# A change to a kernel

A Trainium2 kernel in Tile. Each change is traced through the code before it is run; then its result is given, and at the end why.

## The inputs

From the reference program:

~~~python
D_MODEL = 1024
BATCH = 1
SEQ = 2048
DEPTH = 1
N_MEM = 256
CONV_WIDTH = D_MODEL // 2
CONV_KERNEL = 31
RET_WIDTH = D_MODEL - CONV_WIDTH
RET_HEADS = 4
RET_HEAD_DIM = RET_WIDTH // RET_HEADS
RET_CHUNK = 128
ROPE_BASE = 10000.0
IN_COLS = 2 * CONV_WIDTH + 4 * RET_WIDTH
SPLITS = (CONV_WIDTH, 2 * CONV_WIDTH, 2 * CONV_WIDTH + RET_WIDTH,
          2 * CONV_WIDTH + 2 * RET_WIDTH, 2 * CONV_WIDTH + 3 * RET_WIDTH)
XATTN_HEADS = 4
XATTN_HEAD_DIM = D_MODEL // XATTN_HEADS
D_FF = 4 * D_MODEL
LN_EPS = 1e-5
DN_ALPHA = (2.0 * DEPTH) ** 0.25
DN_BETA = (8.0 * DEPTH) ** -0.25
kernel_name = "deepnorm_conformer_retention_hybrid"
_first_inputs = setup_inputs
_narrow_inputs = setup_inputs
~~~

The reference program's inputs, by name, type and shape:

~~~text
x: float32 [1, 2048, 1024]
mem: float32 [1, 256, 1024]
w_in: float32 [1, 1024, 3072]
conv_w: float32 [1, 31, 512]
conv_b: float32 [1, 512]
conv_ln_g: float32 [1, 512]
conv_ln_b: float32 [1, 512]
ret_gn_g: float32 [1, 512]
ret_gn_b: float32 [1, 512]
w_out: float32 [1, 1024, 1024]
ln1_g: float32 [1, 1024]
ln1_b: float32 [1, 1024]
w_xq: float32 [1, 1024, 1024]
w_xk: float32 [1, 1024, 1024]
w_xv: float32 [1, 1024, 1024]
w_xo: float32 [1, 1024, 1024]
ln2_g: float32 [1, 1024]
ln2_b: float32 [1, 1024]
w_up: float32 [1, 1024, 4096]
w_down: float32 [1, 4096, 1024]
ln3_g: float32 [1, 1024]
ln3_b: float32 [1, 1024]
~~~

## The kernel

This version passes the check below.

~~~python
import math
from contextlib import ExitStack
import numpy as np
import concourse.bass as bass
import concourse.tile as tile
from concourse import mybir
from concourse.masks import make_identity
from concourse._compat import with_exitstack
F32 = mybir.dt.float32
F32R = mybir.dt.float32r
AF = mybir.ActivationFunctionType
ALU = mybir.AluOpType
PSUM = bass.MemoryType.PSUM
P = 128
D = 1024
S = 2048
KT = D // P
T = 1024
NH = S // T
CW = 512
TAPS = 31
HEADS = 4
HD = 128
NMEM = 256
XH = 4
DFF = 4096
FT = DFF // P
NF = FT // 2
DEEP = 4
EPS = 1e-5
ALPHA = 2.0 ** 0.25
BUFS = {"V": 3, "W": 1, "X": 16, "Ya": 10, "Yb": 6, "Z": 8, "R": 4, "B": 2, "Ha": 2, "Hb": 3, "Hc": 3}
@with_exitstack
def hybrid_layer(ctx: ExitStack, tc: tile.TileContext, a: dict, out: bass.AP):
    nc = tc.nc
    sp = nc.sync
    ordered = {"pe": False, "rest": False}
    def follow(ins, other):
        tc.add_manual_dep(ins.ins, other.ins.name,
                          mybir.DependencyInfo(mybir.DependencyClass.NoSync, mybir.DependencyReason.DATA),
                          reason="order as written")
    class Engine:
        def __init__(self, eng, kind):
            self.eng, self.kind, self.last = eng, kind, None
        def __getattr__(self, name):
            fn = getattr(self.eng, name)
            def op(*args, **kw):
                ins = fn(*args, **kw)
                if ordered[self.kind]:
                    if self.last is not None:
                        follow(ins, self.last)
                    self.last = ins
                return ins
            return op
    pe = Engine(nc.tensor, "pe")
    dve, act, pool = (Engine(e, "rest") for e in (nc.vector, nc.scalar, nc.gpsimd))
    scratch = ctx.enter_context(tc.tile_pool(name="scratch", bufs=1, space=bass.MemoryType.DRAM))
    cu_d = scratch.tile([4, P, S], F32, name="cu_d")
    rt_d = scratch.tile([4, P, S], F32, name="rt_d")
    x1_d = scratch.tile([S, D], F32, name="x1_d")
    x2_d = scratch.tile([S, D], F32, name="x2_d")
    xo_d = [scratch.tile([P, 7, 4, 512], F32, name=f"xo_d{h}") for h in range(NH)]
    h_d = [scratch.tile([P, 4, 2, 2, NF, P], F32, name=f"h_d{h}") for h in range(NH)]
    wdo_d = [[scratch.tile([P, 2, 512], F32, name=f"wdo_d{f}_{i}") for i in range(7)] for f in range(FT // 2)]
    const = ctx.enter_context(tc.tile_pool(name="const", bufs=1))
    small = ctx.enter_context(tc.tile_pool(name="small", bufs=4))
    slots = ctx.enter_context(tc.tile_pool(name="slots", bufs=1))
    psum = ctx.enter_context(tc.tile_pool(name="psum", bufs=1, space=PSUM))
    def sb(tag, shape, name, dtype=F32):
        return slots.tile(shape, dtype, name=name, tag=tag, bufs=BUFS[tag])
    def pp(name, cols=512):
        return psum.tile([P, cols], F32, name=name, tag="p", bufs=3)
    def pt_(name):
        return psum.tile([P, 512], F32, name=name, tag="t", bufs=1)
    def psm(name, cols=512):
        return psum.tile([P, cols], F32, name=name, tag="s", bufs=2)
    def pw(name):
        return psum.tile([P, 512], F32, name=name, tag="w", bufs=2)
    last_load = [None]
    def load(dst, src):
        i = sp.dma_start(dst, src)
        if last_load[0] is not None:
            follow(i, last_load[0])
        last_load[0] = i
        return i
    ident = const.tile([P, P], F32, name="ident")
    make_identity(nc, ident)
    eps_t = const.tile([P, 1], F32, name="eps_t")
    pool.memset(eps_t, EPS)
    mhalf = const.tile([P, 4], F32, name="mhalf")
    pool.memset(mhalf, -0.5)
    def matmul(ps, lhsT, rhs, start, stop, **kw):
        pe.matmul(ps, lhsT=lhsT, rhs=rhs, start=start, stop=stop, **kw)
    def transpose(dst, src):
        pe.transpose(dst, src, ident)
    def passes(ps, lhi, llo, rhi, rlo, first, last, **kw):
        matmul(ps, lhi, rhi, first, False, **kw)
        matmul(ps, lhi, rlo, False, False, **kw)
        matmul(ps, llo, rhi, False, last, **kw)
    def run(units, hooks):
        hooks = sorted(hooks, key=lambda q: q[0])
        for i, unit in enumerate(units):
            while hooks and hooks[0][0] <= i:
                hooks.pop(0)[1]()
            unit()
        for _, fn in hooks:
            fn()
    def lo_pool(lo, raw, hi):
        shape = raw.shape
        if len(shape) == 2 and shape[1] > 512:
            for o in range(0, shape[1], 512):
                lo_pool(lo[:, o:o + 512], raw[:, o:o + 512], hi[:, o:o + 512])
        elif len(shape) == 3 and shape[1] * shape[2] > 512:
            for o in range(0, shape[1], shape[1] // 2):
                q = slice(o, o + shape[1] // 2)
                pool.tensor_tensor(lo[:, q, :], raw[:, q, :], hi[:, q, :].bitcast(F32), op=ALU.subtract)
        else:
            pool.tensor_tensor(lo, raw, hi.bitcast(F32), op=ALU.subtract)
    def lo_dve(lo, raw, hi):
        dve.tensor_tensor(lo, raw, hi.bitcast(F32), op=ALU.subtract)
    def half_stats(src, st, i):
        if st is None:
            st = small.tile([P, 2, 6], F32, name="st", tag="st")
        dve.bn_stats(st[:, i, :], src[:, i * 512:(i + 1) * 512])
        return st
    def mean_rstd(src, width, st=None):
        n = width // 512
        if st is None:
            for i in range(n):
                st = half_stats(src, st, i)
        mv = small.tile([P, 2], F32, name="mv", tag="mv")
        dve.bn_aggr(mv, st[:, :n, :])
        rs = small.tile([P, 1], F32, name="rs", tag="rs")
        pool.tensor_tensor(rs, mv[:, 1:2], eps_t, op=ALU.add)
        pool.tensor_tensor(rs, rs, mhalf[:, :1], op=ALU.pow)
        return mv, rs
    def norm(z, st=None):
        norm_late(z, st)()
    def norm_late(z, st=None):
        mv, rs = mean_rstd(z, D, st)
        nb = small.tile([P, 1], F32, name="nb", tag="nb")
        pool.tensor_scalar(nb, mv[:, 0:1], rs, -1.0, op0=ALU.mult, op1=ALU.mult)
        return lambda: act.activation(z, z, AF.Identity, scale=rs, bias=nb)
    def affine(z, g, b, dst, cut=512):
        for eng, sl in ((dve, slice(0, cut)), (pool, slice(cut, 1024)))[:1 if cut == D else 2]:
            eng.tensor_tensor(z[:, sl], z[:, sl], g[:, sl], op=ALU.mult)
            eng.tensor_tensor(z[:, sl], z[:, sl], b[:, sl], op=ALU.add)
        return sp.dma_start(dst, z)
    def layer_norm(z, g, b, dst):
        norm(z)
        return affine(z, g, b, dst)
    def layer_norm_last(z, g, b, dst, st):
        mv, rs = mean_rstd(z, D, st)
        nb = small.tile([P, 1], F32, name="nb", tag="nb")
        pool.tensor_scalar(nb, mv[:, 0:1], rs, -1.0, op0=ALU.mult, op1=ALU.mult)
        sl = slice(704, 1024)
        act.activation(z[:, sl], z[:, sl], AF.Identity, scale=rs, bias=nb)
        pool.tensor_tensor(z[:, sl], z[:, sl], g[:, sl], op=ALU.mult)
        pool.tensor_tensor(z[:, sl], z[:, sl], b[:, sl], op=ALU.add)
        for q in (slice(0, 352), slice(352, 704)):
            dve.scalar_tensor_tensor(z[:, q], z[:, q], mv[:, 0:1], g[:, q], op0=ALU.subtract, op1=ALU.mult)
            dve.scalar_tensor_tensor(z[:, q], z[:, q], rs, b[:, q], op0=ALU.mult, op1=ALU.add)
            sp.dma_start(dst[:, q], z[:, q])
        act.dma_start(dst[:, sl], z[:, sl])
    convw = const.tile([P, 4, TAPS], F32, name="convw")
    convb = const.tile([P, 4], F32, name="convb")
    halo = const.tile([P, 4, TAPS - 1], F32, name="halo")
    mask = const.tile([P, P], F32, name="mask")
    vsc = const.tile([P, HEADS], F32, name="vsc")
    epsn = const.tile([P, HEADS], F32, name="epsn")
    gng = const.tile([P, HEADS], F32, name="gng")
    gnb = const.tile([P, HEADS], F32, name="gnb")
    def load_consts():
        load(convw, a["conv_w"])
        load(convb, a["conv_b"])
        load(mask, a["mask"])
        load(vsc, a["vsc"])
        load(epsn, a["epsn"])
        load(gng, a["ret_gn_g"])
        load(gnb, a["ret_gn_b"])
        dve.tensor_scalar(convw, convw, 0.5, None, op0=ALU.mult)
        dve.tensor_scalar(gng, gng, 0.5, None, op0=ALU.mult)
        dve.tensor_scalar(gnb, gnb, 0.5, None, op0=ALU.mult)
    pending = []
    turn = [0]
    def pump(n):
        for _ in range(n):
            if not pending:
                return
            turn[0] += 1
            q = pending[turn[0] % min(2, len(pending))]
            q.pop(0)()
            if not q:
                pending.remove(q)
    def taps(n, units):
        return [((2 * i + 1) * units // (2 * n), lambda: pump(1)) for i in range(n)]
    def queue_conv(h, c, tb, u):
        state = {}
        o = tb * 512
        def first():
            state["acc"] = pw("cacc")
            dve.tensor_scalar(state["acc"], u[:, o:o + 512], convw[:, c, 0:1], convb[:, c:c + 1],
                              op0=ALU.mult, op1=ALU.add)
        def tap(k):
            dve.scalar_tensor_tensor(state["acc"], u[:, o + k:o + k + 512], convw[:, c, k:k + 1],
                                     state["acc"], op0=ALU.mult, op1=ALU.add)
        def last():
            tap(TAPS - 1)
            ev = sb("Z", [P, 512], "cev")
            act.copy(ev, state["acc"])
            t0 = h * T + o
            sp.dma_start(cu_d[c, :, t0:t0 + 512], ev)
        pending.append([first] + [lambda k=k: tap(k) for k in range(1, TAPS - 1)] + [last])
    feed = []
    fed = [0, 0]
    def raw_ahead(upto):
        while fed[0] < min(upto, len(feed)):
            feed[fed[0]].append(feed[fed[0]][0]())
            fed[0] += 1
    def split_next():
        raw_ahead(fed[1] + 4)
        _, split, raw = feed[fed[1]]
        fed[1] += 1
        split(raw)
    def feed_x(h, tb, k):
        def go():
            raw = sb("R", [P, 2, 512], "xraw")
            t0 = h * T + tb * 512
            load(raw, a["xT"][:, k:k + 2, t0:t0 + 512])
            return raw
        def split(raw):
            hi = sb("X", [P, 2, 512], "xhi", F32R)
            lo = sb("X", [P, 2, 512], "xlo", F32R)
            act.copy(hi, raw)
            (lo_pool if h else lo_dve)(lo, raw, hi)
            xall.setdefault((h, tb), []).append((hi, lo))
        feed.append([go, split])
    def feed_w(i, k):
        def go():
            raw = sb("R", [P, 2, 384], "wraw")
            _, c, part = groups[i]
            load(raw, a["w_in"][c + 4 * part][:, k:k + 2, :])
            return raw
        def split(raw):
            hi = sb("Ya" if k < 6 else "Yb", [P, 2, 384], "whi", F32R)
            lo = sb("Ya" if k < 4 else "Yb", [P, 2, 384], "wlo", F32R)
            act.copy(hi, raw)
            lo_pool(lo, raw, hi)
            wq.setdefault(i, []).append((hi, lo))
        feed.append([go, split])
    def feed_out(k):
        def go():
            raw = sb("R", [P, D], "worw")
            load(raw, a["w_out"][k])
            return raw
        def split(raw):
            hi = sb("X", [P, D], "wohi", F32R)
            lo = sb("X", [P, D], "wolo", F32R)
            act.copy(hi, raw)
            (lo_dve if k < 4 and k % 2 else lo_pool)(lo, raw, hi)
            wout[k] = (hi, lo)
        feed.append([go, split])
    cd = [(1.0 - 2.0 ** (-5 - i)) ** P for i in range(HEADS)]
    states = sb("Z", [P, 2, HEADS, P], "states")
    later = []
    def stages():
        cur = later[:]
        later.clear()
        return cur
    def head_tile(h, hd, tt, wg, sg, gn, extra):
        xt = xall[h, tt // 4]
        tk = slice((tt % 4) * P, (tt % 4 + 1) * P)
        gi = h * (T // P) + tt
        aux = sb("Hc", [P, 4, P], "aux")
        act.dma_start(aux[:, 0:2, :], a["rope"][gi])
        ps = pp("pjh", 384)
        def unit(k):
            xh, xl = xt[k // 2]
            wh, wl = wg[k // 2]
            passes(ps, xh[:, k % 2, tk], xl[:, k % 2, tk], wh[:, k % 2, :], wl[:, k % 2, :], k == 0, k == KT - 1)
        run([lambda k=k: unit(k) for k in range(KT)], stages() + extra + taps(2 if (h, hd) == (NH - 1, 3) and tt > 3 else 4 if tt else 2, 8))
        qk4 = ps[:, 0:256].rearrange("p (g s d) -> p g s d", g=2, s=2)
        rab = sb("Ha", [P, 512], "rab")
        def v4(t):
            return t.rearrange("p (g s d) -> p g s d", g=2, s=2)
        def tab(i):
            return aux[:, i, :].rearrange("p (s d) -> p s d", s=2).unsqueeze(1).broadcast_to([P, 2, 2, 64])
        dve.tensor_tensor(v4(rab[:, 0:256]), qk4, tab(0), op=ALU.mult)
        dve.tensor_tensor(v4(rab[:, 256:512]), qk4[:, :, ::-1, :], tab(1), op=ALU.mult)
        vt = aux[:, 2, :]
        act.activation(vt, ps[:, 256:384], AF.Copy, scale=vsc[:, hd:hd + 1])
        qkb = sb("Hb", [P, 512], "qkb")
        qk, qkT = qkb[:, 0:256], qkb[:, 256:512]
        dve.tensor_tensor(qk, rab[:, 0:256], rab[:, 256:512], op=ALU.add)
        new, old = states[:, gi % 2, hd, :], states[:, (gi + 1) % 2, hd, :]
        sT = aux[:, 3, :]
        j = tt % 4
        if j == 0:
            gn["yr"] = sb("B", [P, 2, 512], "yr")
            gn["bst"] = small.tile([P, 4, 6], F32, name="bst", tag="bst")
            gn["mv"] = small.tile([P, 4, 2], F32, name="mv4", tag="mv4")
        yr, bst, mv4 = gn["yr"], gn["bst"], gn["mv"]
        ysb = yr[:, 0, :]
        def s1():
            pt = pt_("pt")
            transpose(pt[:, 0:P], qk[:, 0:P])
            transpose(pt[:, P:2 * P], qk[:, P:2 * P])
            act.copy(qkT, pt[:, 0:256])
            psW = psm("psW", P)
            matmul(psW, qk[:, P:2 * P], vt, True, True)
            if gi == 0:
                act.copy(new, psW)
            else:
                dve.scalar_tensor_tensor(new, old, cd[hd], psW, op0=ALU.mult, op1=ALU.add)
        def s2():
            psS = psm("psS", P)
            matmul(psS, qkT[:, P:2 * P], qkT[:, 0:P], True, True)
            dve.scalar_tensor_tensor(sT, psS, 1.0 / cd[hd], mask, op0=ALU.mult, op1=ALU.mult)
            later.append((2, s3))
        def s3():
            psY = psm("psY", P)
            matmul(psY, sT, vt, True, gi == 0)
            if gi:
                matmul(psY, qkT[:, 0:P], old, False, True)
            act.copy(ysb[:, j * P:(j + 1) * P], psY)
            dve.bn_stats(bst[:, j, :], ysb[:, j * P:(j + 1) * P])
            dve.bn_aggr(mv4[:, j, :], bst[:, j, :])
            if j < 3:
                return
            rs4 = small.tile([P, 4], F32, name="rs4", tag="rs4")
            pool.tensor_tensor(rs4, mv4[:, :, 1], epsn[:, hd:hd + 1].broadcast_to([P, 4]), op=ALU.add)
            pool.tensor_tensor(rs4, rs4, mhalf, op=ALU.pow)
            gn["rs"] = rs4
            later.append((1, s4))
        def s4():
            rs4 = gn["rs"]
            for i in range(4):
                y = ysb[:, i * P:(i + 1) * P]
                dve.tensor_scalar(y, y, mv4[:, i, 0:1], rs4[:, i:i + 1], op0=ALU.subtract, op1=ALU.mult)
            later.append((6, s5))
        def s5():
            pyt = pt_("pyt")
            for i in range(4):
                transpose(pyt[:, i * P:(i + 1) * P], ysb[:, i * P:(i + 1) * P])
            r = yr[:, 1, :]
            act.activation(r, pyt, AF.Identity, scale=gng[:, hd:hd + 1], bias=gnb[:, hd:hd + 1])
            tb = tt // 4
            pool.tensor_tensor(r, r, sg[:, tb * 512:(tb + 1) * 512], op=ALU.mult)
            t0 = h * T + tb * 512
            sp.dma_start(rt_d[hd, :, t0:t0 + 512], r)
        later.append((4, s1))
        later.append((8, s2))
    NT = S // P
    wout = {}
    def bcast(tag, names, width):
        t = sb(tag, [P, len(names), width], "bc_" + names[0])
        for i, n in enumerate(names):
            load(t[:, i, :], a[n].partition_broadcast(P))
        return [t[:, i, :] for i in range(len(names))]
    order = [4, 5, 6, 7, 0, 1, 2, 3]
    blk = {}
    ready = {}
    clgb = []
    def load_b(tt):
        if tt % 2 == 0:
            t0 = tt * P
            for nm, src in (("c", cu_d), ("r", rt_d)):
                blk[nm, tt] = blk[nm, tt + 1] = sb("Ya", [P, 4, 256], nm + "blk")
                load(blk[nm, tt], src[:, :, t0:t0 + 256].rearrange("c p t -> p c t"))
        xr = sb("Z", [P, D], "xr")
        load(xr, a["x"][tt * P:(tt + 1) * P, :])
        ready[tt] = [xr]
    def prep_b(tt, bank):
        cblk = blk.pop(("c", tt))
        tk = slice((tt % 2) * P, (tt % 2 + 1) * P)
        pt = bank("bt")
        for c in range(4):
            transpose(pt[:, c * P:(c + 1) * P], cblk[:, c, tk])
        ready[tt] += [pt, *mean_rstd(pt, CW)]
    def prep_b1(tt):
        xr, pt, mv, rs = ready[tt]
        rblk = blk.pop(("r", tt))
        clg, clb = clgb
        tk = slice((tt % 2) * P, (tt % 2 + 1) * P)
        hhi = sb("Yb", [P, KT, P], "hhi", F32R)
        hlo = sb("Yb", [P, KT, P], "hlo", F32R)
        z = sb("Ha", [P, CW], "z")
        dve.scalar_tensor_tensor(z, pt, mv[:, 0:1], clg, op0=ALU.subtract, op1=ALU.mult)
        dve.scalar_tensor_tensor(z, z, rs, clb, op0=ALU.mult, op1=ALU.add)
        th = sb("Hb", [P, CW], "thb")
        act.activation(th, z, AF.Tanh, scale=0.5)
        act.copy(hhi[:, 4:8, :], rblk[:, :, tk])
        lo_pool(hlo[:, 4:8, :], rblk[:, :, tk], hhi[:, 4:8, :])
        def silu():
            dve.scalar_tensor_tensor(z, th, 1.0, z, op0=ALU.add, op1=ALU.mult)
        ready[tt] = [xr, hhi, hlo, z, silu]
    def prep_b2(tt):
        xr, hhi, hlo, z, _ = ready[tt]
        pb = psm("bt2")
        for c in range(4):
            transpose(pb[:, c * P:(c + 1) * P], z[:, c * P:(c + 1) * P])
        h2 = hhi[:, 0:4, :].rearrange("p c t -> p (c t)")
        l2 = hlo[:, 0:4, :].rearrange("p c t -> p (c t)")
        act.mul(h2, pb, 0.5)
        dve.scalar_tensor_tensor(l2, pb, 0.5, h2.bitcast(F32), op0=ALU.mult, op1=ALU.subtract)
    def out_b(tt, hooks):
        xr, hhi, hlo = ready.pop(tt)[:3]
        ps = [pp("po") for _ in range(2)]
        def unit(n, i):
            sl = slice(n * 512, (n + 1) * 512)
            k = order[i]
            whi, wlo = wout[k]
            passes(ps[n], hhi[:, k, :], hlo[:, k, :], whi[:, sl], wlo[:, sl], i == 0, i == KT - 1)
            if i == KT - 1:
                dve.scalar_tensor_tensor(xr[:, sl], xr[:, sl], ALPHA, ps[n], op0=ALU.mult, op1=ALU.add)
        if tt == 0:
            seq = [(n, i) for q in range(2) for n in range(2) for i in range(4 * q, 4 * q + 4)]
        else:
            seq = [(n, i) for n in range(2) for i in range(KT)]
        run([lambda q=q: unit(*q) for q in seq], hooks)
        layer_norm(xr, l1g, l1b, x1_d[tt * P:(tt + 1) * P, :])
    def load_cln():
        clgb.extend(bcast("Ya", ["conv_ln_g", "conv_ln_b"], CW))
        load_b(0)
    def tail_hooks(tt):
        hooks = {1: [(1, load_cln)], 5: [(1, lambda: prep_b(0, pp)), (7, lambda: prep_b1(0))],
                 6: [(3, lambda: ready[0][4]()), (5, lambda: load_b(1))], 7: [(1, lambda: prep_b2(0))]}
        return hooks.get(tt, [])
    mem = []
    def load_mem():
        for k in range(0, KT, 4):
            raw = sb("R", [P, 4, NMEM], "mraw")
            load(raw, a["memT"][:, k:k + 4, :])
            hi = sb("Ya", [P, 4, NMEM], "mhi", F32R)
            lo = sb("Ya", [P, 4, NMEM], "mlo", F32R)
            act.copy(hi, raw)
            lo_pool(lo, raw, hi)
            mem.append((hi, lo))
    def load_c(w, i, dve_lo, tag="Yb"):
        raw = sb("R", [P, D], "craw")
        load(raw, a[w][i])
        hi = sb(tag, [P, D], "chi", F32R)
        lo = sb(tag, [P, D], "clo", F32R)
        act.copy(hi, raw)
        (lo_dve if dve_lo else lo_pool)(lo, raw, hi)
        return hi, lo
    KP = range(0, KT, 2)
    groups = [(h, c, part) for h in range(NH) for c in range(4) for part in range(2)]
    wq = {}
    xall = {}
    for k in KP:
        feed_x(0, 0, k)
        feed_w(0, k)
    plan = [("x", 0, 1)] + [("w", i) for i in range(1, 9)] + [("x", 1, 0), ("x", 1, 1)]
    plan += [("w", i) for i in range(9, 16)]
    for kind, *q in plan:
        for k in KP:
            (feed_x if kind == "x" else feed_w)(*q, k)
    for k in order:
        feed_out(k)
    for _ in range(2 * len(KP)):
        split_next()
    load_consts()
    ordered["pe"] = ordered["rest"] = True
    for gi, (h, c, part) in enumerate(groups):
        wg = wq.pop(gi)
        if part == 0:
            u = sb("Z", [P, TAPS - 1 + T], "u")
            if h == 0:
                pool.memset(u[:, :TAPS - 1], 0.0)
            else:
                pool.tensor_copy(u[:, :TAPS - 1], halo[:, c, :])
            sg = sb("Z", [P, T], "sg")
            for tb in range(2):
                ps = [pp("pj") for _ in range(3)]
                th = sb("Z", [P, 2, 512], "th")
                o = TAPS - 1 + tb * 512
                def proj(j, k):
                    wh, wl = wg[k // 2]
                    xh, xl = xall[h, tb][k // 2]
                    w = slice(j * P, (j + 1) * P)
                    passes(ps[j], wh[:, k % 2, w], wl[:, k % 2, w], xh[:, k % 2, :], xl[:, k % 2, :],
                           k == 0, k == KT - 1)
                if gi == 0 and tb == 0:
                    seq = [(j, k) for k in range(KT) for j in (1, 0, 2)]
                else:
                    seq = [(j, k) for j in (1, 0, 2) for k in range(KT)]
                def gate_u():
                    act.activation(th[:, 0, :], ps[1], AF.Tanh, scale=0.5)
                    dve.scalar_tensor_tensor(u[:, o:o + 512], th[:, 0, :], 1.0, ps[0], op0=ALU.add, op1=ALU.mult)
                at = 24 if gi == 0 and tb == 0 else 16
                hooks = stages() + taps(14 if tb == 0 else 15, 24) + [(at, gate_u)]
                hooks += [(6 * i + 3, split_next) for i in range(4 if c == 0 else 2)]
                run([lambda q=q: proj(*q) for q in seq], hooks)
                act.activation(th[:, 1, :], ps[2], AF.Tanh, scale=0.5)
                pump(2)
                dve.scalar_tensor_tensor(sg[:, tb * 512:(tb + 1) * 512], th[:, 1, :], 1.0, ps[2],
                                        op0=ALU.add, op1=ALU.mult)
                queue_conv(h, c, tb, u)
            if h + 1 < NH:
                pool.tensor_copy(halo[:, c, :], u[:, T:T + TAPS - 1])
        else:
            gn = {}
            for tt in range(T // P):
                last = h == NH - 1 and c == 3
                hooks = tail_hooks(tt) if last else []
                if (tt < 4 and not last) or (tt >= 4 and c == 3):
                    hooks.append((2, split_next))
                head_tile(h, c, tt, wg, sg, gn, hooks)
    ordered["rest"] = False
    cw = []
    for tt in range(NT):
        hooks = stages()
        if tt + 2 < NT:
            load_b(tt + 2)
        if tt == 0:
            for k in range(4):
                split_next()
            hooks = [(n - n // 3, fn) for n, fn in hooks]
            hooks += [(n, lambda: [fn() for _, fn in stages()]) for n in (9, 12, 15)]
            l1g, l1b = [bcast("B", [n], D)[0] for n in ("ln1_g", "ln1_b")]
            hooks += [(1, lambda: prep_b(1, pp)), (4, lambda: prep_b1(1)), (5, lambda: ready[1][4]())]
        if tt + 2 < NT:
            at = 2 if tt else 11
            hooks += [(at, lambda tt=tt: prep_b(tt + 2, pt_)), (at + 3, lambda tt=tt: prep_b1(tt + 2)),
                      (at + 4, lambda tt=tt: ready[tt + 2][4]())]
        if tt + 1 < NT:
            hooks.append((9, lambda tt=tt: prep_b2(tt + 1)))
        out_b(tt, hooks)
        pump(12)
        if tt == 6:
            pump(4 * TAPS)
        if tt == NT - 4:
            load_mem()
            cw.append(load_c("w_xk", 0, False))
        if tt == NT - 2:
            cw.append(load_c("w_xk", 1, True, "Ya"))
            cw.append(load_c("w_xk", 2, False, "Ya"))
    ordered["pe"] = False
    kvT = {}
    for nm, w in (("k", "w_xk"), ("v", "w_xv")):
        tl = []
        for ct in range(KT):
            if nm == "k" and ct < len(cw):
                hi, lo = cw[ct]
            else:
                hi, lo = load_c(w, ct, ct % 2)
            if ct % 4 == 0:
                tl.append((sb("Z", [P, 4, NMEM], "thi", F32R), sb("Z", [P, 4, NMEM], "tlo", F32R)))
            ps = pp("pc")
            for k in range(KT):
                mh, ml = mem[k // 4]
                c = slice(k * P, (k + 1) * P)
                passes(ps[:, :NMEM], hi[:, c], lo[:, c], mh[:, k % 4, :], ml[:, k % 4, :], k == 0, k == KT - 1)
            th, tlo = tl[-1][0][:, ct % 4, :], tl[-1][1][:, ct % 4, :]
            act.copy(th, ps[:, :NMEM])
            lo_dve(tlo, ps[:, :NMEM], th)
        kvT[nm] = tl
    qk_t = {}
    for hd in range(XH):
        wt = [load_c("w_xq", 2 * hd + i, i) for i in range(2)]
        n, o = hd // 2, slice((hd % 2) * NMEM, (hd % 2 + 1) * NMEM)
        for fp in range(KT // 2):
            if hd % 2 == 0:
                qk_t[fp, n] = (sb("X", [P, 2, 512], "qkh", F32R), sb("X", [P, 2, 512], "qkl", F32R))
            ps = pp("pc").rearrange("p (f m) -> p f m", f=2)
            for f in range(2):
                fs = slice((2 * fp + f) * P, (2 * fp + f + 1) * P)
                for i in range(2):
                    k = 2 * hd + i
                    kh, kl = kvT["k"][k // 4]
                    passes(ps[:, f, :], wt[i][0][:, fs], wt[i][1][:, fs], kh[:, k % 4, :], kl[:, k % 4, :],
                           i == 0, i == 1)
            qh, ql = qk_t[fp, n]
            act.copy(qh[:, :, o], ps)
            lo_dve(ql[:, :, o], ps, qh[:, :, o])
    vo = []
    def vo_tile(name):
        i = 2 * len(vo) + (name == "vol")
        return sb("Ya" if i < 10 else "Yb", [P, D], name, F32R)
    vh = [[("Ha", "Ha"), ("Hb", "Hc")], [("Hb", "Hb"), ("Hc", "Hc")]]
    for hd in range(XH):
        raws = []
        for i in range(2):
            raw = sb("R", [P, D], "oraw")
            load(raw, a["w_xo"][2 * hd + i])
            raws.append(raw)
        outs = []
        for mt in range(2):
            t = (vo_tile("voh"), vo_tile("vol"))
            vo.append(t)
            outs.append(t)
        for n in range(2):
            sl = slice(n * 512, (n + 1) * 512)
            wt = []
            for i in range(2):
                ta, tb_ = vh[n][i]
                hi = sb(ta, [P, 512], "ohi", F32R)
                lo = sb(tb_, [P, 512], "olo", F32R)
                act.copy(hi, raws[i][:, sl])
                (lo_dve if i else lo_pool)(lo, raws[i][:, sl], hi)
                wt.append((hi, lo))
            for mt in range(2):
                ps = pp("pc")
                for i in range(2):
                    k = 2 * hd + i
                    th, tl = kvT["v"][k // 4]
                    ms = slice(mt * P, (mt + 1) * P)
                    passes(ps, th[:, k % 4, ms], tl[:, k % 4, ms], wt[i][0], wt[i][1], i == 0, i == 1)
                act.copy(outs[mt][0][:, sl], ps)
                lo_dve(outs[mt][1][:, sl], ps, outs[mt][0][:, sl])
    stage = {}
    probs = {}
    def d_load(tt):
        xr = sb("Z", [P, D], "xd")
        load(xr, x1_d[tt * P:(tt + 1) * P, :])
        stage[tt] = xr
    def d_in(tt, g):
        if g == 0:
            hi = sb("R", [P, KT, P], "dhi", F32R)
            lo = sb("R", [P, KT, P], "dlo", F32R)
            stage[tt] = (stage[tt], hi, lo)
        xr, hi, lo = stage[tt]
        pt = (pt_ if g else psm)("dt")
        for c in range(4):
            o = (g * 4 + c) * P
            transpose(pt[:, c * P:(c + 1) * P], xr[:, o:o + P])
        hs = hi[:, g * 4:(g + 1) * 4, :].rearrange("p c t -> p (c t)")
        act.copy(hs, pt)
        lo_dve(lo[:, g * 4:(g + 1) * 4, :].rearrange("p c t -> p (c t)"), pt, hs)
    def d_score(tt, n, ps, hooks):
        xr, hi, lo = stage[tt]
        def unit(k):
            qh, ql = qk_t[k // 2, n]
            passes(ps, hi[:, k, :], lo[:, k, :], qh[:, k % 2, :], ql[:, k % 2, :], k == 0, k == KT - 1)
        run([lambda k=k: unit(k) for k in range(KT)], hooks)
    def d_soft(tt, n, ps, pr, mx, sm):
        h2 = slice(2 * n, 2 * n + 2)
        dve.tensor_reduce(mx[:, h2], ps.rearrange("p (h m) -> p h m", h=2), op=ALU.max,
                          axis=mybir.AxisListType.X)
        dve.tensor_scalar(mx[:, h2], mx[:, h2], -1.0 / 16.0, None, op0=ALU.mult)
        for i in range(2):
            hd = 2 * n + i
            ms = slice(hd * NMEM, (hd + 1) * NMEM)
            act.activation(pr[:, ms], ps[:, i * NMEM:(i + 1) * NMEM], AF.Exp, scale=1.0 / 16.0,
                           bias=mx[:, hd:hd + 1], accum_out=sm[:, hd:hd + 1])
        dve.reciprocal(sm[:, h2], sm[:, h2])
        for i in range(2):
            hd = 2 * n + i
            ms = slice(hd * NMEM, (hd + 1) * NMEM)
            dve.tensor_scalar(pr[:, ms], pr[:, ms], sm[:, hd:hd + 1], None, op0=ALU.mult)
    ph = [[("Ha", "Ha"), ("Hb", "Hb")], [("Hb", "Hc"), ("Hc", "Hc")]]
    def d_probs(tt, g):
        pr, parts = probs[tt]
        pt = (psm if g else pt_)("dp")
        for c in range(4):
            o = (g * 4 + c) * P
            transpose(pt[:, c * P:(c + 1) * P], pr[:, o:o + P])
        ta, tb_ = ph[tt % 2][g]
        hi = sb(ta, [P, 512], "phi", F32R)
        lo = sb(tb_, [P, 512], "plo", F32R)
        act.copy(hi, pt)
        lo_dve(lo, pt, hi)
        parts.append((hi, lo))
    def d_out(tt, hooks=()):
        xr = stage.pop(tt)[0]
        parts = probs.pop(tt)[1]
        ps = [pp("po") for _ in range(2)]
        def unit(n, k):
            sl = slice(n * 512, (n + 1) * 512)
            hi, lo = parts[k // 4]
            c = slice((k % 4) * P, (k % 4 + 1) * P)
            passes(ps[n], hi[:, c], lo[:, c], vo[k][0][:, sl], vo[k][1][:, sl], k == 0, k == KT - 1)
            if k == KT - 1:
                dve.scalar_tensor_tensor(xr[:, sl], xr[:, sl], ALPHA, ps[n], op0=ALU.mult, op1=ALU.add)
        run([lambda q=(n, k): unit(*q) for n in range(2) for k in range(KT)], list(hooks))
        normed[tt] = xr
        return layer_norm(xr, l2g, l2b, x2_d[tt * P:(tt + 1) * P, :])
    normed = {}
    pair = {}
    def x2_turn(tt, g):
        xr = normed[tt]
        pt = (pt_ if g else psm)("xt")
        for c in range(4):
            o = (g * 4 + c) * P
            transpose(pt[:, c * P:(c + 1) * P], xr[:, o:o + P])
        if g:
            normed.pop(tt)
        h, j = tt // 8, tt % 8 // 2
        half = [slice(0, 512), slice(512, 1024)]
        def keep(i, t):
            sp.dma_start(xo_d[h][:, i - 1, :, j * P:(j + 1) * P], t.rearrange("p (k t) -> p k t", k=4))
        if g == 0:
            pair[tt % 2] = sb("V" if tt < NT - 2 else "Ya", [P, D], "xv")
        x0 = pair[0]
        if tt % 2 == 0:
            act.copy(x0[:, half[g]], pt)
            keep((1, 2)[g], x0[:, half[g]])
            return
        x1 = pair[1]
        if g == 0:
            ts = pair[2] = sb("V" if tt < NT - 2 else "Yb", [P, D], "xs")
            act.copy(x1[:, half[0]], pt)
            dve.tensor_tensor(ts[:, half[0]], pt, x0[:, half[0]], op=ALU.subtract)
            keep(5, ts[:, half[0]])
        else:
            ts = pair[2]
            act.copy(x1[:, half[1]], pt)
            keep(3, x1[:, half[1]])
            dve.tensor_tensor(ts[:, half[1]], pt, ts[:, half[0]], op=ALU.subtract)
            dve.tensor_tensor(x1[:, half[0]], pt, x1[:, half[0]], op=ALU.subtract)
            keep(6, ts[:, half[1]])
            keep(7, x1[:, half[0]])
            pool.tensor_tensor(x0[:, half[1]], x0[:, half[1]], ts[:, half[1]], op=ALU.subtract)
            keep(4, x0[:, half[1]])
    first_load = [True]
    def eload(dst, src):
        i = load(dst, src)
        if first_load[0]:
            follow(i, stores[NT - 4])
            first_load[0] = False
        return i
    TURN = [1, 2, 6, 7, 5, 3, 4]
    XTAG = {1: "X", 2: "X", 6: "X", 7: "X", 5: "Ya", 3: "Ya", 4: "Yb"}
    xo = {}
    def x_operand(h, i):
        parts = []
        for k in (0, 2):
            raw = sb("R", [P, 2, 512], "er")
            eload(raw, xo_d[h][:, i - 1, k:k + 2, :])
            hi = sb(XTAG[i], [P, 2, 512], "ehi", F32R)
            lo = sb(XTAG[i], [P, 2, 512], "elo", F32R)
            act.copy(hi, raw)
            lo_dve(lo, raw, hi)
            parts.append((hi, lo))
        xo[h, i] = parts
    def split(z, src, lo):
        act.copy(z[:, 0, :], src)
        lo(z[:, 1, :], src, z[:, 0, :])
    def left_sums(a11, a12, a21, a22, s1, s2, s4, eng):
        eng.tensor_tensor(s1, a21, a22, op=ALU.add)
        eng.tensor_tensor(s2, s1, a11, op=ALU.subtract)
        eng.tensor_tensor(a21, a11, a21, op=ALU.subtract)
        eng.tensor_tensor(s4, a12, s2, op=ALU.subtract)
        return {1: a11, 2: a12, 3: s4, 4: a22, 5: s1, 6: s2, 7: a21}
    wup = {}
    def up_weights(f):
        a0, a1 = sb("R", [P, D], "ur0"), sb("R", [P, D], "ur1")
        eload(a0, a["w_up"][2 * f])
        eload(a1, a["w_up"][2 * f + 1])
        sa, sc = sb("V", [P, D], "us"), sb("W", [P, 512], "us4")
        c0, c1 = slice(0, 512), slice(512, 1024)
        ops = left_sums(a0[:, c0], a0[:, c1], a1[:, c0], a1[:, c1], sa[:, c0], sa[:, c1], sc, pool)
        for i in TURN:
            z = sb("Z", [P, 2, 512], "uo", F32R)
            split(z, ops[i], lo_pool if i == 4 else lo_dve)
            wup[f, i] = z
    def down_weights(f):
        b0, b1 = sb("R", [P, D], "dr0"), sb("R", [P, D], "dr1")
        eload(b0, a["w_down"][2 * f])
        eload(b1, a["w_down"][2 * f + 1])
        c0, c1 = slice(0, 512), slice(512, 1024)
        sa, t4 = sb("V", [P, D], "ds"), sb("W", [P, 512], "ds4")
        pool.tensor_tensor(sa[:, c0], b0[:, c1], b0[:, c0], op=ALU.subtract)
        pool.tensor_tensor(sa[:, c1], b1[:, c1], sa[:, c0], op=ALU.subtract)
        pool.tensor_tensor(b0[:, c1], b1[:, c1], b0[:, c1], op=ALU.subtract)
        pool.tensor_tensor(t4, b1[:, c0], sa[:, c1], op=ALU.subtract)
        ops = {1: b0[:, c0], 2: b1[:, c0], 3: b1[:, c1], 4: t4, 5: sa[:, c0], 6: sa[:, c1], 7: b0[:, c1]}
        for n, i in enumerate(TURN):
            z = sb(("Ya", "Yb")[n % 2], [P, 2, 512], "dw", F32R)
            split(z, ops[i], lo_dve)
            sp.dma_start(wdo_d[f][i - 1], z.bitcast(F32))
    class Chain:
        pass
    def up_product(ps, c, i, start):
        w = wup.pop((c.f, i))
        x = xo[c.h, i]
        for k in range(4):
            hi, lo = x[k // 2]
            sl = slice(k * P, (k + 1) * P)
            passes(ps, w[:, 0, sl], w[:, 1, sl], hi[:, k % 2, :], lo[:, k % 2, :], start and k == 0, k == 3,
                   skip_group_check=True)
    def h_tile(c, f, tb):
        return sb("Hc" if f == tb else "Ha", [P, 4, P], "hs"), h_d[c.h][:, :, f, tb, c.f, :]
    def squared(c, f, tb, ps, snap):
        t, dst = h_tile(c, f, tb)
        ps = ps.rearrange("p (q t) -> p q t", q=4)
        if snap is None:
            act.activation(t, ps, AF.Relu)
            dve.scalar_tensor_tensor(t, ps, 0.0, t, op0=ALU.max, op1=ALU.mult)
        else:
            dve.tensor_tensor(t, ps, snap.rearrange("p (q t) -> p q t", q=4), op=ALU.add)
            act.activation(t, t, AF.Relu)
            act.activation(t, t, AF.Square)
        sp.dma_start(dst, t)
    def snapshot(ps):
        t = sb("Hb", [P, 512], "sn")
        act.copy(t, ps)
        return t
    def up_rest3(c):
        up_product(c.a, c, 3, False)
        squared(c, 0, 1, c.a, None)
    def up_rest4(c):
        up_product(c.c, c, 4, False)
        squared(c, 1, 0, c.c, c.s2)
    DOWN_AT = [[2, 4, 6, 8, 10, 12, 14], [1, 3, 4, 6, 8, 9, 11, 13, 14]]
    def up_phase(h, extra, nxt):
        last = None
        final = FT // 2 - 1
        for f in range(FT // 2):
            c = Chain()
            c.h, c.f = h, f
            if f < final or h + 1 < NH:
                up_weights((f + 1) % (final + 1))
            if f in DOWN_AT[h]:
                down_weights(7 * h + DOWN_AT[h].index(f))
            end = nxt if f == final else lambda i: None
            c.a = pp("ua")
            up_product(c.a, c, 1, True)
            end(1)
            s1 = snapshot(c.a)
            for fn in extra.get(f, ()):
                fn()
            b = pw("ub")
            up_product(b, c, 2, True)
            end(2)
            squared(c, 0, 0, b, s1)
            if last:
                up_rest3(last)
            up_product(c.a, c, 6, False)
            end(6)
            c.s2 = snapshot(c.a)
            if last:
                up_rest4(last)
            c.c = psm("uc")
            up_product(c.c, c, 7, True)
            end(7)
            up_product(c.a, c, 5, False)
            s3 = snapshot(c.a)
            squared(c, 1, 1, c.c, s3)
            end(5)
            last = c
        up_rest3(last)
        nxt(3)
        up_rest4(last)
        nxt(4)
    wdn = {}
    DOWN = 2 * NF
    def w_load(f, i):
        tag = "X" if i in (1, 2, 6, 7) else "Ya" if i in (5, 3) or f % 4 < 2 else "V"
        z = sb(tag, [P, 2, 512], "do", F32R)
        eload(z.bitcast(F32), wdo_d[f % NF][i - 1])
        wdn[f, i] = z
    hraw = {}
    hops = {}
    hn = [0]
    def h_load(k, tags):
        h, q = k // NF, k % 4
        raw = {}
        f0 = k % NF
        m = min(DEEP, NF - f0)
        for n, (f, tb) in enumerate(((0, 0), (0, 1), (1, 1), (1, 0))):
            raw[f, tb] = sb(tags[n], [P, DEEP, P], "hr")
            eload(raw[f, tb][:, :m, :], h_d[h][:, q, f, tb, f0:f0 + m, :])
            if m < DEEP:
                eload(raw[f, tb][:, m:, :], h_d[h][:, q, f, tb, :DEEP - m, :])
        hraw[k] = raw, [sb(t, [P, DEEP, P], "hs") for t in tags[4:]]
    def h_sum(k, n):
        raw, (s1, s2, s4) = hraw[k]
        if n == 0:
            dve.tensor_tensor(s1, raw[0, 1], raw[1, 1], op=ALU.add)
        elif n == 1:
            dve.tensor_tensor(s2, s1, raw[0, 0], op=ALU.subtract)
        elif n == 2:
            dve.tensor_tensor(raw[0, 1], raw[0, 0], raw[0, 1], op=ALU.subtract)
        else:
            dve.tensor_tensor(s4, raw[1, 0], s2, op=ALU.subtract)
    def h_split(k, i):
        raw, (s1, s2, s4) = hraw[k]
        src = {1: raw[0, 0], 2: raw[1, 0], 3: s4, 4: raw[1, 1], 5: s1, 6: s2, 7: raw[0, 1]}[i]
        z = sb("R" if hn[0] % 10 < 4 else "Yb", [P, 2, DEEP, P], "ho", F32R)
        hn[0] += 1
        act.copy(z[:, 0], src)
        (lo_dve if i in (6, 7, 3) else lo_pool)(z[:, 1], src, z[:, 0])
        hops[k, i] = z
    acc = {}
    def load_acc(h, q):
        for tt in (2 * q, 2 * q + 1):
            z = sb("Z", [P, D], "acc")
            eload(z, x2_d[h * T + tt * P:h * T + (tt + 1) * P, :])
            acc[h, tt] = z
    def down_product(c, ps, i, start):
        z = hops.pop((c.k, i))
        for j in range(DEEP):
            w = wdn[c.k + j, i]
            passes(ps, z[:, 0, j, :], z[:, 1, j, :], w[:, 0, :], w[:, 1, :], start and j == 0, j == DEEP - 1,
                   skip_group_check=True)
        wdn.pop((c.k, i))
    fresh = {}
    def add_to(c, row, n, ps):
        key = c.k // NF, 2 * (c.k % 4) + row
        z = acc[key][:, n * 512:(n + 1) * 512]
        if (key, n) in fresh:
            dve.tensor_tensor(z, z, ps, op=ALU.add)
        else:
            fresh[key, n] = True
            dve.scalar_tensor_tensor(z, z, ALPHA, ps, op0=ALU.mult, op1=ALU.add)
    class Norm:
        def __init__(self, h, tt):
            self.z = acc[h, tt]
            self.dst = out[h * T + tt * P:h * T + (tt + 1) * P, :]
        def stats(self):
            self.late = norm_late(self.z)
        def scale(self):
            self.late()
        def finish(self):
            affine(self.z, l3g, l3b, self.dst)
    NORMS = {13: [(0, 0, 3)], 14: [(0, 1, 0), (0, 2, 3)], 15: [(0, 3, 0)], 16: [(0, 4, 0), (0, 5, 3)],
             17: [(0, 6, 0)], 18: [(0, 7, 0)],
             29: [(1, 0, 3)], 30: [(1, 1, 0), (1, 2, 3)], 31: [(1, 3, 0), (1, 4, 3), (1, 5, 4)]}
    def down_all():
        last = None
        carry = []
        for k in range(DOWN):
            c = Chain()
            c.k = k
            nx = k + 1 if k + 1 < DOWN else None
            todo = {u: [] for u in range(8)}
            for u, fn in carry:
                todo[u].append(fn)
            carry = []
            for h, tt, u in NORMS.get(k, ()):
                o = Norm(h, tt)
                for j, fn in enumerate((o.stats, o.scale, o.finish)):
                    if u + j < 7:
                        todo[u + j].append(fn)
                    else:
                        carry.append((u + j - 7, fn))
            if nx is not None:
                todo[1].append(lambda: (h_sum(nx, 0), h_split(nx, 1)))
                todo[2].append(lambda: (h_sum(nx, 1), h_split(nx, 2)))
                todo[4].append(lambda: (h_sum(nx, 2), h_split(nx, 6), h_split(nx, 7), h_sum(nx, 3)))
                todo[5].append(lambda: (h_split(nx, 5), h_split(nx, 3)))
                todo[6].append(lambda: h_split(nx, 4))
            def after(u, i):
                f = k + DEEP if i not in (3, 4) else k + DEEP - 1
                if f < DOWN + DEEP - 1 and (i not in (3, 4) or k):
                    w_load(f, i)
                if u == 5 and k + 2 < DOWN:
                    h_load(k + 2, ["Hb", "Hb", "Hb", "Ha", "Hc", "Hc", "Hc"])
                if u == 2 and k + 1 < DOWN and (k + 1) % NF < 4:
                    load_acc((k + 1) // NF, (k + 1) % 4)
                for fn in todo[u]:
                    fn()
            c.a = pp("da")
            down_product(c, c.a, 1, True)
            add_to(c, 0, 0, c.a)
            after(0, 1)
            b = pw("db")
            down_product(c, b, 2, True)
            add_to(c, 0, 0, b)
            after(1, 2)
            if last:
                down_product(last, last.a, 3, False)
                add_to(last, 0, 1, last.a)
            after(2, 3)
            down_product(c, c.a, 6, False)
            add_to(c, 1, 0, c.a)
            after(3, 6)
            if last:
                down_product(last, last.c, 4, False)
                add_to(last, 1, 0, last.c)
            after(4, 4)
            c.c = psm("dc")
            down_product(c, c.c, 7, True)
            add_to(c, 1, 1, c.c)
            after(5, 7)
            down_product(c, c.a, 5, False)
            add_to(c, 1, 1, c.a)
            after(6, 5)
            last = c
        for _, fn in carry:
            fn()
        down_product(last, last.c, 4, False)
        add_to(last, 1, 0, last.c)
        o = Norm(1, 7)
        o.stats()
        z = acc[1, 6]
        st = half_stats(z, None, 0)
        o.scale()
        o.finish()
        down_product(last, last.a, 3, False)
        add_to(last, 0, 1, last.a)
        t0 = T + 6 * P
        layer_norm_last(z, l3g, l3b, out[t0:t0 + P, :], half_stats(z, st, 1))
    for tt in range(3):
        d_load(tt)
    for tt in range(2):
        for g in range(2):
            d_in(tt, g)
    l2g, l2b = [bcast("B", [n], D)[0] for n in ("ln2_g", "ln2_b")]
    stores = {}
    ordered["pe"] = True
    for tt in range(NT + 1):
        ph0 = [(3, lambda: d_probs(tt - 1, 0)), (5, lambda: d_probs(tt - 1, 1))] if tt else []
        out_hooks = []
        if tt < NT:
            pr = sb("Z", [P, D], "pr")
            sm = small.tile([P, XH], F32, name="sm", tag="sm")
            mx = small.tile([P, XH], F32, name="mx", tag="mx")
            ps = pw("psc")
            d_score(tt, 0, ps, ph0)
            d_soft(tt, 0, ps, pr, mx, sm)
            ps = pw("psc")
            hooks = []
            if tt + 3 < NT:
                d_load(tt + 3)
            if tt + 2 < NT:
                hooks = [(3, lambda: d_in(tt + 2, 0)), (5, lambda: d_in(tt + 2, 1))]
            d_score(tt, 1, ps, hooks)
            d_soft(tt, 1, ps, pr, mx, sm)
            probs[tt] = (pr, [])
            if tt == NT - 1:
                up_weights(0)
                for i in TURN[:4]:
                    x_operand(0, i)
                out_hooks = [(11, lambda: d_probs(tt, 0)), (13, lambda: d_probs(tt, 1))]
        if 2 <= tt < NT:
            out_hooks += [(4, lambda: x2_turn(tt - 2, 0)), (7, lambda: x2_turn(tt - 2, 1))]
        if tt >= 1:
            stores[tt - 1] = d_out(tt - 1, out_hooks)
    for i in TURN[4:]:
        x_operand(0, i)
    up_phase(0, {0: [lambda: x2_turn(NT - 2, 0), lambda: x2_turn(NT - 2, 1)],
                 1: [lambda: x2_turn(NT - 1, 0), lambda: x2_turn(NT - 1, 1)]}, lambda i: x_operand(1, i))
    l3g, l3b = [bcast("B", [n], D)[0] for n in ("ln3_g", "ln3_b")]
    def first_down(i):
        for f in range(DEEP):
            w_load(f, i)
        if i == 2:
            h_load(0, ["Z"] * 7)
        if i == 5:
            ordered["rest"] = True
    up_phase(1, {}, first_down)
    for n in range(4):
        h_sum(0, n)
    for i in TURN:
        h_split(0, i)
    load_acc(0, 0)
    h_load(1, ["Hb", "Hb", "Hb", "Ha", "Hc", "Hc", "Hc"])
    down_all()
def _constants():
    f32 = np.float32
    half = HD // 2
    inv = np.power(f32(10000.0), -np.linspace(0.0, 1.0, half, dtype=f32)).astype(f32)
    ang = (np.arange(S, dtype=f32)[:, None] * inv[None, :]).astype(f32)
    c, s = np.cos(ang).astype(f32), np.sin(ang).astype(f32)
    rope = np.stack([np.concatenate([c, c], 1), np.concatenate([-s, s], 1)], 1)
    rope = np.ascontiguousarray(rope.reshape(S // P, P, 2, HD))
    i = np.arange(P, dtype=np.float64)
    mask = (i[None, :] >= i[:, None]).astype(f32)
    lg = np.log1p(-2.0 ** (-5.0 - np.arange(HEADS, dtype=np.float64)))
    vsc = np.exp(-lg[None, :] * (i[:, None] + 1.0)).astype(f32)
    cn = np.exp(lg[None, :] * (i[:, None] + 1.0 + P)) * HD ** -0.5
    epsn = (EPS / (cn * cn)).astype(f32)
    return {"rope": rope, "mask": mask, "vsc": vsc, "epsn": epsn}
_ORDER = ["x", "xT", "memT", "w_in", "conv_w", "conv_b", "conv_ln_g", "conv_ln_b", "ret_gn_g", "ret_gn_b",
          "w_out", "ln1_g", "ln1_b", "w_xq", "w_xk", "w_xv", "w_xo", "ln2_g", "ln2_b", "w_up", "w_down",
          "ln3_g", "ln3_b", "rope", "mask", "vsc", "epsn"]
def kernel(**inputs):
    import concourse.bacc as _bacc
    from concourse.bass_utils import run_bass_kernel_spmd as _run
    v = {n: np.asarray(t) for n, t in inputs.items()}
    def tiles(w, cols):
        return w.reshape(KT, P, -1, cols).transpose(2, 1, 0, 3)
    w_in = v["w_in"][0].reshape(KT, P, 6, 4, P)
    groups = [w_in[:, :, [0, 1, 5], c] for c in range(4)] + [w_in[:, :, [2, 3, 4], c] for c in range(4)]
    lay = {
        "x": v["x"][0],
        "xT": v["x"][0].T.reshape(KT, P, S).transpose(1, 0, 2),
        "memT": v["mem"][0].T.reshape(KT, P, NMEM).transpose(1, 0, 2),
        "w_in": np.stack([g.transpose(1, 0, 2, 3).reshape(P, KT, 384) for g in groups]),
        "conv_w": v["conv_w"][0].T.reshape(4, P, TAPS).transpose(1, 0, 2),
        "conv_b": v["conv_b"][0].reshape(4, P).T,
        "ret_gn_g": v["ret_gn_g"][0].reshape(HEADS, P).T,
        "ret_gn_b": v["ret_gn_b"][0].reshape(HEADS, P).T,
        "w_out": v["w_out"][0].reshape(KT, P, D),
        "w_xq": v["w_xq"][0].T.reshape(KT, P, D),
        "w_xk": tiles(v["w_xk"][0], P).reshape(KT, P, D),
        "w_xv": tiles(v["w_xv"][0], P).reshape(KT, P, D),
        "w_xo": v["w_xo"][0].reshape(KT, P, D),
        "w_up": tiles(v["w_up"][0], P).reshape(FT, P, D),
        "w_down": v["w_down"][0].reshape(FT, P, D),
    }
    for n in ("conv_ln_g", "conv_ln_b", "ln1_g", "ln1_b", "ln2_g", "ln2_b", "ln3_g", "ln3_b"):
        lay[n] = v[n][0]
    lay.update(_constants())
    nc = _bacc.Bacc("TRN2", target_bir_lowering=False, num_devices=1, dynamic_dma_scratch_size=1024)
    arrays, aps = {}, {}
    for n in _ORDER:
        arr = np.ascontiguousarray(lay[n])
        arrays[f"in_{n}_dram"] = arr
        aps[n] = nc.dram_tensor(f"in_{n}_dram", arr.shape, mybir.dt.from_np(arr.dtype), kind="ExternalInput").ap()
    out = nc.dram_tensor("out_0_dram", (S, D), F32, kind="ExternalOutput").ap()
    with tile.TileContext(nc) as tc:
        hybrid_layer(tc, aps, out)
    r = _run(nc, [arrays], core_ids=[0])
    return r.results[0]["out_0_dram"].reshape(1, S, D)
~~~

## The check

Each version is built for the chip and then run in the instruction-level simulator with its race detector on. The run must end, and the outputs must be finite and agree with the reference within bounds. A version can fail by a data race, a semaphore race, a deadlock, NaN or inf, wrong values, a read of memory that it has not written, or a refusal by the build. The simulator fills memory that was never written with NaN and refuses most reads of bytes that still belong to an earlier tile. Tile gives a tile its slot at its first write; tiles of one tag take their slots in the order in which the code first writes them, while other ready work may be reordered; a deadlock over slots is found when the kernel is built.

## Change 1, to the kernel above

~~~diff
--- before.py
+++ after.py
@@ -878,8 +878,12 @@
     def h_split(k, i):
         raw, (s1, s2, s4) = hraw[k]
         src = {1: raw[0, 0], 2: raw[1, 0], 3: s4, 4: raw[1, 1], 5: s1, 6: s2, 7: raw[0, 1]}[i]
-        z = sb("R" if hn[0] % 10 < 4 else "Yb", [P, 2, DEEP, P], "ho", F32R)
-        hn[0] += 1
+        if k == 0:
+            tag = "Yb" if i in (3, 4) else "Z"
+        else:
+            tag = "R" if hn[0] % 10 < 4 else "Yb"
+            hn[0] += 1
+        z = sb(tag, [P, 2, DEEP, P], "ho", F32R)
         act.copy(z[:, 0], src)
         (lo_dve if i in (6, 7, 3) else lo_pool)(z[:, 1], src, z[:, 0])
         hops[k, i] = z
@@ -1038,7 +1042,7 @@
         for f in range(DEEP):
             w_load(f, i)
         if i == 2:
-            h_load(0, ["Z"] * 7)
+            h_load(0, ["R"] * 4 + ["V"] * 3)
         if i == 5:
             ordered["rest"] = True
     up_phase(1, {}, first_down)
~~~

### Trace

1. The diff in order.
 - `h_split`: for k == 0 the "ho" tile `[P, 2, DEEP, P]` takes tag Yb for i in (3, 4) and Z for the other five. For k > 0 the R/Yb rotation stays, and `hn[0]` now counts from 0 at k = 1.
 - `first_down`: at i == 2, `h_load(0, ...)` moves four "hr" tiles from Z to R and three "hs" tiles (s1, s2, s4) from Z to V.

2. Sizes. "ho" is 2*4*128*4 = 4096 bytes. Z already holds `u` of 1054 floats (4216 bytes), and Yb holds 4096-byte tiles. "hr" and "hs" are 2048 bytes, while R and V hold 4096-byte tiles. No slot grows, so the space total is unchanged.

3. Operands. `act.copy`, `lo_dve` and `lo_pool` still work SBUF to SBUF on the same shapes. `eload` still fills each "hr" tile before `h_sum(0, n)` reads it. `m = min(4, 16) = 4` at k = 0, so each tile is fully written. Nothing is read under a name left unwritten.

4. Do the four "hr" tiles get R slots? R has 4. At f = 15 of `up_phase(1, ...)` neither `up_weights` nor `down_weights` runs: `f < final` is false, `h + 1 < NH` is false, and `DOWN_AT[1]` ends at 14. The last R tiles are ur0/ur1 and dr0/dr1 from f = 14. The dr pair frees after its splits, which then go to DRAM. The ur pair frees after splits into Z, whose slots come back as the up products consume "uo" tiles. These do not depend on "hr", so R is served.

5. Do the five "ho" tiles fit Z? Z has 8 slots. The "uo" tiles of f = 15 are consumed by the end of `up_rest4(last)`, before the h_split code. Five "ho" plus two "acc" tiles from `load_acc(0, 0)` make 7 of 8, a fit. The two Yb tiles find 6 slots, whose earlier users are "dw" tiles released by stores. This closes.

6. Who else uses V in this window? `w_load` picks `"X" if i in (1, 2, 6, 7) else "Ya" if i in (5, 3) or f % 4 < 2 else "V"`. For i = 4, f = 0 and 1 go to Ya; f = 2 and 3 go to V. `first_down(4)` runs at `nxt(4)`, the end of `up_phase(1, ...)`, and loads f = 0..3. So two "do" tiles, (2,4) and (3,4), take V. `BUFS` gives V three slots.

7. In what order are V tiles first written? The `sb` calls for "hs" stand in `h_load` at i == 2, but a slot is given at first write. s1, s2 and s4 are first written by `h_sum(0, 0)`, `h_sum(0, 1)` and `h_sum(0, 3)`, all after `up_phase(1, {}, first_down)` returns. The DMA writes of do(2,4) and do(3,4) come inside that call. V order is therefore us(15), ds(15), do(2,4), do(3,4), s1, s2, s4.

8. Slots by hand. us and ds free after their splits. do(2,4) takes one slot, do(3,4) a second, s1 the third. s2 then needs one of these three.

9. Can s1 leave first? `dve.tensor_tensor(s2, s1, raw[0, 0], op=ALU.subtract)` is the very instruction that first writes s2, and it reads s1. s1 stays live through it, and also through `h_split(0, 5)`. No slot comes from s1.

10. Can a "do" tile leave first? `down_product` reads `wdn[c.k + j, i]` for j in 0..3, so do(2,4) is read by the i = 4 products of k = 0, 1, 2, and do(3,4) by k = 0..3. The first of them is issued in the k = 1 trip as `down_product(last, last.c, 4, False)`. `ordered["pe"]` is True, so it follows `down_product(c, c.a, 6, False)` of k = 0. That one reads `hops[0, 6]`, made by `h_split(0, 6)` from s2. So s2 waits for a "do" release, and the release waits for a product that needs s2.

11. Could reordering break the cycle? First writes within a tag keep code order, so s1 and s2 cannot pass the "do" loads. `ordered["rest"]` is True from `first_down(5)`, which also holds VectorE in order. In the version before, "hs" sat in Z and V carried only the "do" tiles, so this edge is new.

12. Later rounds: `h_load(k + 2)` uses Hb/Ha/Hc as before, and the R rotation for k = 1 would find the "hr" slots after k = 0's splits. These are never reached.

13. Weighing: R, Z and Yb close. The V tag has four simultaneously needed tiles (two "do", s1, s2) for three slots, on every schedule. The forecast is a slot deadlock found at the build.

Verdict before the run: it deadlocks (chance of passing: 4 in 100).

### Result

The version deadlocked.

~~~text
DeadlockException: Deadlock detected!
Tile hs_17148 (needed by I-17308, InstTensorTensor from kernel.py::48) is waiting for a slot of tag 'V' of pool 'slots' (bufs=3); all of that tag's slots are held by do_17303, do_17305, hs_17147.
If the tiles on a line above must be live at the same time, raise bufs= for their tag or give some of them another tag.
  line 1109, in kernel: with tile.TileContext(nc) as tc:
~~~

## Trying a fix

Steps 6 to 10 found this: hs_17148 is s2, waiting for tag 'V' with bufs=3, while do_17303, do_17305 and hs_17147 (s1) hold it. The sums need slots without long-lived weights; Hc, already used for every later k, supplies three.

~~~diff
--- before.py
+++ after.py
@@ -1043,5 +1043,5 @@
             w_load(f, i)
         if i == 2:
-            h_load(0, ["R"] * 4 + ["V"] * 3)
+            h_load(0, ["R"] * 4 + ["Hc"] * 3)
         if i == 5:
             ordered["rest"] = True
~~~

Hc's earlier tiles leave through stores of the up phase, so s1, s2 and s4 find three slots; the sums for k = 1 follow after the k = 0 splits release them. Hc slots are already 2048 bytes, so space stays equal. Z starts with five "ho" and two "acc", and the next "acc" pair waits only for products 1 and 2. The shifted R/Yb rotation peaks at six Yb tiles in trip 1, the remaining risk, but closes by count. Chance of passing: 89 in 100.

The patched version passed the check.

The pass confirms that s1, s2 and s4 find slots in Hc and that the slots of the other tags close at the build; the patched version was not run on a chip. It cures the fault: the weights and the sums no longer compete for V. It gives up the change's choice of V, and the k = 1 sums now reuse the slots of k = 0's. The code also shows W's one slot and Ha as places, untried.

## Why change 1 failed

The rule that decides it is the check's own: a slot is given at first write, and tiles of one tag are first written in code order. `first_down(4)` runs inside `up_phase(1, {}, first_down)`, so its two V weights precede every sum. Before the change the sums sat in Z, with eight slots, apart from those weights.

On a chip. The build stops while the instructions are being ordered, so no program exists and nothing reaches a chip.

The trace in hindsight. Steps 6 to 10 decided it and hold: two "do" tiles, the first-write order, and the release that needs s2.

Step 5 is false in "whose earlier users are "dw" tiles released by stores". `XTAG` sends i = 4 to Yb, and `x_operand(1, 4)` makes four such tiles there (two hi, two lo), so through `up_phase(1, ...)` four of six Yb slots hold them. They are read last in `up_rest4(last)`, before `h_split(0, 3)`, so the step's conclusion stands.

Step 11 is too narrow in "V carried only the "do" tiles": `up_weights` and `down_weights` put "us" and "ds" there too, as step 7 lists. They free without any "hs" tile, so the new edge stands.

The closings for R and Z agree with the patched version, which keeps those tags and passes.

To carry over. When tiles move to a tag that others share, list that tag's first writes in code order, including those inside callbacks, and check that, wherever a tile must wait, at least one holder can be released without it.
